# Two-layer transformer trunk with stick-breaking and differential attention on one core

A Trainium2 kernel in Tile, and a series of changes to it. Each change is traced through the code, then its result is given.

The kernel keeps `x` in SBUF and runs two layers of attention and a squared-ReLU feed-forward, with fp32 operands split into high and low `F32R` parts so that `three` matmuls rebuild the product in PSUM. `_Weights` loads weight units through three `raw` slots on the sync queue, splits them on ScalarE and VectorE, and hands `whi`/`wlo` pairs to the matmuls. In attention the generator `dense` writes projection and output matmuls while `attn` writes scores, transposes and value products, and a cost model in Python decides how the two are interleaved in the code. PSUM is divided by tag into `mm` 3, `s` 2, `t` 2 and `o` 1 banks. Order between engines comes from tile dependencies, and slots return when every access to the older tile is done.

## The inputs

The reference program's inputs, by name, type and shape:

~~~text
x: float32 [1, 512, 1024]
w_in: float32 [2, 1024, 3072]
w_o: float32 [2, 1024, 1024]
attn_norm: float32 [2, 1024]
subln_norm: float32 [2, 128]
lam_q1: float32 [2, 64]
lam_k1: float32 [2, 64]
lam_q2: float32 [2, 64]
lam_k2: float32 [2, 64]
mlp_norm: float32 [2, 1024]
w_ff1: float32 [2, 1024, 4096]
w_ff2: float32 [2, 4096, 1024]
final_norm: float32 [1024]
~~~

## The kernel

This version passes the check below.

~~~python
import math
from contextlib import ExitStack
import concourse.bass as bass
import concourse.tile as tile
from concourse import mybir
from concourse.masks import make_identity
from concourse._compat import with_exitstack
F32 = mybir.dt.float32
F32R = mybir.dt.float32r
BF16 = mybir.dt.bfloat16
AF = mybir.ActivationFunctionType
ALU = mybir.AluOpType
AX = mybir.AxisListType
PSUM = bass.MemoryType.PSUM
P = 128
S = 512
D = 1024
L = 2
FF = 4096
KC = D // P
FC = FF // P
HC = FC // 2
EPS = 1e-6
SCALE = 0.125
NEG = -1.0e30
END = 2
MMC = 0.000422
ORDER = ("d0", "w0", "d1", "w1", "d2", "w2", "d3", "w3", "s0", "u0", "s1", "u1", "s2", "u2", "s3", "u3")
LAG2, LAG3, KSB = 2, 3, 7
MTB = 1
RA, RB, DLY_V = (21, 8), (29, 16), 3.5
MAN = ()
_CTX = {}
DLY_R, DLY_D, DLY_S = 3.5, 10.0, 6.0
TAIL, ATT, DENSE, CAP = 6.0, 54.0, 145.0, 0.3
SBQ, SBK, SBV, DFQ, DFK, DFV = (i * 512 for i in range(6))
def _unit_list():
    units = []
    def qk(l, cq, ck, b):
        units.append(("p", l, cq + b * P))
        units.append(("p", l, ck + b * P))
    for l in range(L):
        for item in ORDER:
            b = int(item[1])
            if item[0] == "d":
                units.append(("x", l, b, 0))
                units.append(("x", l, b, 1))
            elif item[0] == "s":
                qk(l, SBQ, SBK, b)
            else:
                units.append(("p", l, (SBV if item[0] == "u" else DFV) + b * P))
        for half in (1, 0):
            for j in range(4):
                units.append(("o", l, half, j))
        for half in range(2):
            for f in range(HC):
                units.append(("1", l, half * HC + f))
            for db in range(KC):
                for s in range(2):
                    units.append(("2", l, half, db, s))
            if (l, half) == (L - 1, 1):
                for f in range(FC - END, FC):
                    units.append(("e", l, f))
    return units
_UNITS = _unit_list()
def _ff2_rows(u):
    n = HC - END if (u[1], u[2]) == (L - 1, 1) else HC
    a = u[2] * HC + u[4] * (n // 2)
    return a, a + n // 2
class _Weights:
    def __init__(self, nc, dram, rawp, splp):
        self.nc, self.dram, self.rawp, self.splp = nc, dram, rawp, splp
        self.loaded = self.split = self.used = 0
        self.raw, self.tiles = {}, {}
        self.depth = 3
    def parts(self, i):
        u = _UNITS[i]
        if u[0] == "2":
            a, b = _ff2_rows(u)
            return [(0, (b - a) * P)]
        return [(0, 1024)]
    def load(self, n):
        while self.loaded < min(n, len(_UNITS)):
            i = self.loaded
            t = self.rawp.tile([P, 1024], F32, tag="raw", name=f"raw{i}")
            for a, b in self.parts(i):
                self.nc.sync.dma_start(t[:, a:b], self.dram[i][:, a:b])
            self.raw[i] = t
            self.loaded += 1
    def split_part(self, i, a, b):
        nc = self.nc
        if i not in self.tiles:
            hi = self.splp.tile([P, 1024], F32R, tag="whi", name=f"whi{i}")
            lo = self.splp.tile([P, 1024], F32R, tag="wlo", name=f"wlo{i}")
            self.tiles[i] = (hi, lo)
        hi, lo = self.tiles[i]
        raw = self.raw[i]
        nc.scalar.activation(hi[:, a:b], raw[:, a:b], AF.Copy)
        nc.vector.tensor_tensor(out=lo[:, a:b], in0=raw[:, a:b], in1=hi[:, a:b].bitcast(F32), op=ALU.subtract)
    def do_split(self, n):
        while self.split < min(n, len(_UNITS)):
            i = self.split
            self.load(i + 1)
            for a, b in self.parts(i):
                self.split_part(i, a, b)
            self.split += 1
            self.load(i + self.depth)
    def next(self, kind):
        i = self.used
        assert _UNITS[i][0] in kind
        self.used += 1
        self.do_split(i + 2)
        return self.tiles.pop(i)
@with_exitstack
def trunk(ctx, tc, xT, w, gains, lamv, cos, sin, out):
    nc = tc.nc
    cp = ctx.enter_context(tc.tile_pool(name="cp", bufs=1))
    wraw = ctx.enter_context(tc.tile_pool(name="wraw", bufs=3))
    wspl = ctx.enter_context(tc.tile_pool(name="wspl", bufs=2))
    ps = ctx.enter_context(tc.tile_pool(name="ps", bufs=2, space=PSUM))
    def bank(tag, name, bufs=2):
        return ps.tile([P, 512], F32, tag=tag, name=name, bufs=bufs)
    if MAN:
        ctx.enter_context(tc.manual_schedule(engines={getattr(mybir.EngineType, e) for e in MAN}))
    W = _Weights(nc, w, wraw, wspl)
    x = cp.tile([P, KC, S], F32, tag="x", name="x")
    g_all = cp.tile([P, 42], F32, tag="g", name="g_all")
    nc.scalar.dma_start(g_all, gains)
    raws = [wraw.tile([P, 1024], F32, tag="raw", name="raw0")]
    for c in range(KC):
        nc.sync.dma_start(x[:, c, :], xT[c])
        if c % 2 == 0:
            nc.sync.dma_start(raws[0][:, c * P : (c + 2) * P], w[0][:, c * P : (c + 2) * P])
    W.raw = {0: raws[0]}
    W.loaded = 1
    W.load(3)
    ident = cp.tile([P, P], F32, tag="ident", name="ident")
    make_identity(nc, ident)
    ones = cp.tile([P, 1], F32, tag="ones", name="ones")
    nc.vector.memset(ones, 1.0)
    mhalf = cp.tile([P, 4], F32, tag="mhalf", name="mhalf")
    nc.vector.memset(mhalf, -0.5)
    edge = cp.tile([P, S], F32, tag="edge", name="edge")
    nc.gpsimd.memset(edge[:, 0:384], 0.0)
    nc.vector.tensor_copy(edge[:, 384:512], ident)
    cos_t = cp.tile([P, S], F32, tag="cos", name="cos_t")
    sin_t = cp.tile([P, S], F32, tag="sin", name="sin_t")
    def gcol(which, l, c):
        i = {"attn": l * 8, "mlp": 16 + l * 8, "final": 32, "sub": 40 + l}[which] + c
        return g_all[:, i : i + 1]
    nlam = cp.tile([P, L], F32, tag="nlam", name="nlam")
    gsub = cp.tile([P, L], F32, tag="gsub", name="gsub")
    h_hi = cp.tile([P, KC, S], F32R, tag="h_hi", name="h_hi")
    h_lo = cp.tile([P, KC, S], F32R, tag="h_lo", name="h_lo")
    ssq = cp.tile([P, S], F32, tag="ssq", name="ssq")
    rcol = cp.tile([P, 4], F32, tag="rcol", name="rcol")
    rbc = cp.tile([P, S], F32, tag="rbc", name="rbc")
    ms = cp.tile([P, 4], F32, tag="ms", name="ms")
    chi = cp.tile([P, 4], F32R, tag="chi", name="chi")
    clo = cp.tile([P, 4], F32, tag="clo", name="clo")
    ones_r = cp.tile([P, 1], F32R, tag="onesr", name="ones_r")
    nc.vector.memset(ones_r.bitcast(F32), 1.0)
    def split(hi, lo, src):
        nc.scalar.activation(hi, src, AF.Copy)
        nc.vector.tensor_tensor(out=lo, in0=src, in1=hi.bitcast(F32), op=ALU.subtract)
    def make_h(c, g):
        nc.scalar.activation(h_hi[:, c, :], x[:, c, :], AF.Copy, scale=g)
        nc.vector.scalar_tensor_tensor(
            out=h_lo[:, c, :], in0=x[:, c, :], scalar=g, in1=h_hi[:, c, :].bitcast(F32),
            op0=ALU.mult, op1=ALU.subtract)
    def add_sq(c, first, sqt, eng=nc.gpsimd, sqe=None):
        if first:
            nc.scalar.activation(ssq, x[:, c, :], AF.Square)
            return
        sq = sqt("sq")
        if sqe is not None:
            sqe.tensor_mul(sq, x[:, c, :], x[:, c, :])
        else:
            nc.scalar.activation(sq, x[:, c, :], AF.Square)
        eng.tensor_tensor(out=ssq, in0=ssq, in1=sq, op=ALU.add)
    def rms_a(src, inv_n, col, name, eng, dgt):
        pt = bank("t", "rs_" + name)
        for j in range(4):
            nc.tensor.matmul(pt[:, j : j + 1], src[:, j * P : (j + 1) * P], ones, start=True, stop=True)
        nc.vector.tensor_scalar(out=ms, in0=pt[:, 0:4], scalar1=inv_n, scalar2=EPS, op0=ALU.mult, op1=ALU.add)
        nc.gpsimd.tensor_tensor(out=col, in0=ms, in1=mhalf, op=ALU.pow)
        nc.vector.tensor_copy(chi, col)
        nc.vector.tensor_sub(clo, col, chi.bitcast(F32))
        dg_hi, dg_lo = dgt("dgh" + name), dgt("dgl" + name)
        idb = ident.unsqueeze(1).to_broadcast([P, 4, P])
        eng.tensor_mul(
            dg_hi.rearrange("p (j t) -> p j t", j=4), idb, chi.bitcast(F32).unsqueeze(2).to_broadcast([P, 4, P]))
        eng.tensor_mul(
            dg_lo.rearrange("p (j t) -> p j t", j=4), idb, clo.unsqueeze(2).to_broadcast([P, 4, P]))
        return dg_hi, dg_lo
    def rms_b(bc, name, dg):
        dg_hi, dg_lo = dg
        pb = bank("t", "rb_" + name)
        nc.tensor.matmul(pb, ones_r.to_broadcast([P, P]), dg_hi, start=True, stop=False)
        nc.tensor.matmul(pb, ones_r.to_broadcast([P, P]), dg_lo, start=False, stop=True)
        nc.scalar.copy(bc, pb)
    def three(pt, a, b, first, last):
        ah, al = a
        bh, bl = b
        nc.tensor.matmul(pt, ah, bh, start=first, stop=False)
        nc.tensor.matmul(pt, ah, bl, start=False, stop=False)
        nc.tensor.matmul(pt, al, bh, start=False, stop=last)
    def hpair(c):
        return h_hi[:, c, :], h_lo[:, c, :]
    def wpair(u, c, n=P):
        return u[0][:, c * n : (c + 1) * n], u[1][:, c * n : (c + 1) * n]
    def block(name, tag="mm"):
        pt = bank(tag, name, 3 if tag == "mm" else 2)
        u = W.next("px" if name[0] == "p" else "1")
        for c in range(KC):
            three(pt, wpair(u, c), hpair(c), c == 0, c == KC - 1)
            yield pt if c == KC - 1 else None
    def constants(a2):
        nc.sync.dma_start(cos_t, cos)
        nc.sync.dma_start(sin_t, sin)
        lam_in = a2.tile([P, L * 4 * 64], F32, tag="t", name="lam_in", bufs=4)
        nc.sync.dma_start(lam_in, lamv.partition_broadcast(P))
        lam4 = lam_in.rearrange("p (l j d) -> p l j d", l=L, j=4)
        lam_pr = a2.tile([P, L, 2, 128], F32, tag="t", name="lam_pr", bufs=4)[:, :, :, 0:64]
        lam_sm = cp.tile([P, L, 2], F32, tag="lamsm", name="lam_sm")
        lam_ex = cp.tile([P, L, 2], F32, tag="lamex", name="lam_ex")
        for l in range(L):
            for m in range(2):
                nc.vector.tensor_mul(lam_pr[:, l, m, :], lam4[:, l, 2 * m, :], lam4[:, l, 2 * m + 1, :])
                nc.vector.tensor_reduce(out=lam_sm[:, l, m : m + 1], in_=lam_pr[:, l, m, :], axis=AX.X, op=ALU.add)
        nc.scalar.activation(lam_ex.rearrange("p l m -> p (l m)"), lam_sm.rearrange("p l m -> p (l m)"), AF.Exp)
        for l in range(L):
            li = 0.8 - 0.6 * math.exp(-0.3 * l)
            nc.vector.tensor_sub(nlam[:, l : l + 1], lam_ex[:, l, 1:2], lam_ex[:, l, 0:1])
            nc.vector.tensor_scalar_add(nlam[:, l : l + 1], nlam[:, l : l + 1], -li)
            nc.vector.tensor_scalar_mul(gsub[:, l : l + 1], gcol("sub", l, 0), 1.0 - li)
    def finale(us, pool):
        ws = [W.next("e") for _ in range(END)]
        for t in range(2):
            tk = slice(256 * t, 256 * t + 256)
            for db in range(KC):
                sqf = pool.tile([P, 256], F32, tag="sqf", name=f"sqf{t}{db}")
                pt = bank("mm", f"fe{t}{db}", 3)[:, 0:256]
                for f in range(END):
                    three(pt, wpair(ws[f], db), [r[:, tk] for r in us[f]], f == 0, f == END - 1)
                nc.vector.tensor_add(x[:, db, tk], x[:, db, tk], pt)
                if db == 0:
                    nc.scalar.activation(ssq[:, tk], x[:, db, tk], AF.Square)
                else:
                    nc.scalar.activation(sqf[:, 0:256], x[:, db, tk], AF.Square)
                    nc.vector.tensor_add(ssq[:, tk], ssq[:, tk], sqf[:, 0:256])
                nc.scalar.activation(x[:, db, tk], x[:, db, tk], AF.Copy, scale=gcol("final", 0, db))
        for t in range(2):
            tk = slice(256 * t, 256 * t + 256)
            pt = bank("t", f"rs_f{t}")
            for j in range(2):
                sl = slice(256 * t + j * P, 256 * t + j * P + P)
                nc.tensor.matmul(pt[:, j : j + 1], ssq[:, sl], ones, start=True, stop=True)
            m = pool.tile([P, 2], F32, tag="fm", name=f"fm{t}")
            r = pool.tile([P, 2], F32, tag="fr", name=f"fr{t}")
            nc.vector.tensor_scalar(out=m, in0=pt[:, 0:2], scalar1=1.0 / D, scalar2=EPS, op0=ALU.mult, op1=ALU.add)
            nc.gpsimd.tensor_tensor(out=r, in0=m, in1=mhalf[:, 0:2], op=ALU.pow)
            pb = bank("s", f"rb_f{t}")
            for j in range(2):
                nc.tensor.matmul(
                    pb[:, j * P : (j + 1) * P], r[:, j : j + 1].to_broadcast([P, P]), ident, start=True, stop=True)
            nc.scalar.copy(rbc[:, tk], pb[:, 0:256])
            for c in range(0, KC, 2):
                y = pool.tile([P, 2, 256], F32, tag="y", name=f"y{t}{c}", bufs=4)
                for k in range(2):
                    eng = nc.gpsimd if (c, k) in ((0, 1), (4, 0), (6, 1)) else nc.vector
                    eng.tensor_mul(y[:, k, :], x[:, c + k, tk], rbc[:, tk])
                nc.sync.dma_start(out[c : c + 2, :, tk].rearrange("c p t -> p c t"), y)
    for l in range(L):
        with ExitStack() as actx:
            ap_ = actx.enter_context(tc.tile_pool(name=f"at{l}", bufs=1))
            a2 = actx.enter_context(tc.tile_pool(name=f"a2{l}", bufs=2))
            md_hi = ap_.tile([P, 4, S], F32R, tag="mdh", name=f"mdh{l}")
            md_lo = ap_.tile([P, 4, S], F32R, tag="mdl", name=f"mdl{l}")
            vs = ap_.tile([P, 4, 8, P], F32R, tag="vs", name=f"vs{l}")
            vd_hi = ap_.tile([P, 4, 512], F32R, tag="vdh", name=f"vdh{l}")
            vd_lo = ap_.tile([P, 4, 512], F32R, tag="vdl", name=f"vdl{l}")
            ms_hi, ms_lo = vd_hi, vd_lo
            zt = []
            for i in range(2):
                zh = ap_.tile([P, 512], F32R, tag=f"zh{i}", name=f"zh{l}_{i}")
                zl = ap_.tile([P, 512], F32R, tag=f"zl{i}", name=f"zl{l}_{i}")
                nc.gpsimd.memset(zh[:, 0:128].bitcast(F32), 0.0)
                nc.gpsimd.memset(zl[:, 0:128].bitcast(F32), 0.0)
                zt.append((zh, zl))
            zn = [0]
            def tt(name):
                return a2.tile([P, S], F32, tag="t", name=name, bufs=4)
            def tr(name):
                return a2.tile([P, S], F32R, tag="hl", name=name, bufs=4)
            if l == 0:
                for c in range(KC):
                    if c % 2 == 0:
                        W.split_part(0, c * P, (c + 2) * P)
                    make_h(c, gcol("attn", 0, c))
                W.split = 1
                for c in range(KC):
                    add_sq(c, c == 0, tt, nc.vector, nc.gpsimd if c % 2 else None)
                constants(a2)
            def evict_v(pt, kind, b, which):
                t = tt(f"tv{l}{kind}{b}")
                nc.vector.tensor_mul(t, pt, rbc)
                def rest():
                    tv = bank("t", f"vT{l}{kind}{b}")
                    for tb in range(4):
                        nc.tensor.transpose(tv[:, tb * P : (tb + 1) * P], t[:, tb * P : (tb + 1) * P], ident)
                    if kind == "u":
                        hi, lo = (vs[:, :, 2 * b : 2 * b + 2, a : a + 64] for a in (0, 64))
                        src = tv.rearrange("p (t h e) -> p t h e", t=4, h=2)
                    else:
                        hi, lo = (v[:, :, b * P : (b + 1) * P] for v in (vd_hi, vd_lo))
                        src = tv.rearrange("p (t e) -> p t e", t=4)
                    nc.scalar.activation(hi, src, AF.Copy)
                    nc.vector.tensor_tensor(out=lo, in0=src, in1=hi.bitcast(F32), op=ALU.subtract)
                    ready[("vs" if kind == "u" else "vd", b)] = clock[0] + 1.5
                defer(DLY_V, rest)
            stacks = {}
            dgs = {}
            heads = {}
            later = []
            def defer(delay, fn):
                later.append((clock[0] + delay, fn))
                later.sort(key=lambda e: e[0])
            def stack_tiles(kind, b, which):
                nm = f"{l}{kind}{b}{which}"
                out = [a2.tile([P, 2, S], F32R, tag="st" + which, name="st" + nm)]
                if which == "k":
                    out.append(a2.tile([64, 2, S], F32R, tag="kl", name="kl" + nm))
                stacks[(kind, b, which)] = out
                return out
            def move(dst, src):
                nc.sync.dma_start(dst.bitcast(F32), src.bitcast(F32))
            def evict_s(pt, kind, b, which):
                nm = f"{l}{kind}{b}{which}"
                t = tt("t" + nm)
                nc.vector.scalar_tensor_tensor(
                    out=t, in0=pt, scalar=SCALE if which == "q" else 1.0, in1=rbc, op0=ALU.mult, op1=ALU.mult)
                hi, lo = tr("h" + nm), tr("l" + nm)
                split(hi, lo, t)
                st = stack_tiles(kind, b, which)
                for m in range(2):
                    r = slice(64 * m, 64 * m + 64)
                    move(st[0][0:64, m, :], hi[r, :])
                    move(st[0][64:128, m, :], (lo if which == "q" else hi)[r, :])
                    if which == "k":
                        move(st[1][:, m, :], lo[r, :])
                if which == "k":
                    ready[(kind, b)] = clock[0] + DLY_S
            def evict_d(pt, kind, b, which):
                nm = f"{l}{kind}{b}{which}"
                u, v = tt("u" + nm), tt("v" + nm)
                nc.vector.tensor_mul(u, pt, cos_t)
                nc.vector.tensor_mul(v, pt, sin_t)
                if which == "q":
                    heads[("x", b)] = (u, v)
                    return
                u1, v1 = heads.pop(("x", b))
                def rest():
                    nc.gpsimd.tensor_sub(u1, u1, v)
                    nc.gpsimd.tensor_add(v1, v1, u)
                    q, = stack_tiles(kind, b, "q")
                    k, kl = stack_tiles(kind, b, "k")
                    for j, o in enumerate((u1, v1)):
                        hi, lo = tr(f"h{nm}{j}"), tr(f"l{nm}{j}")
                        split(hi, lo, o)
                        d0 = slice(32 * j, 32 * j + 32)
                        d1 = slice(64 + 32 * j, 64 + 32 * j + 32)
                        for m in range(2):
                            rq = slice(32 * m, 32 * m + 32)
                            rk = slice(64 + 32 * m, 64 + 32 * m + 32)
                            move(q[d0, m, :], hi[rq, :])
                            move(q[d1, m, :], lo[rq, :])
                            move(kl[d0, m, :], lo[rk, :])
                            nc.scalar.activation(k[d0, m, :], o[rk, :], AF.Copy)
                            nc.scalar.activation(k[d1, m, :], o[rk, :], AF.Copy)
                    ready[(kind, b)] = clock[0] + DLY_D
                defer(DLY_R, rest)
            def scores(pt, st, m, i):
                wd = P * (i + 1)
                wp = max(wd, 256)
                q = st["q"][0]
                k, kl = st["k"]
                qs = slice(i * P, (i + 1) * P)
                nc.tensor.matmul(pt[:, 0:wp], q[:, m, qs], k[:, m, 0:wp], start=True, stop=False)
                nc.tensor.matmul(pt[:, 0:wp], q[0:64, m, qs], kl[:, m, 0:wp], start=False, stop=True)
            def s1_sb(u):
                b, m, half = u["b"], u["m"], u["half"]
                st = {w: stacks[("s", b, w)] for w in "qk"}
                u["w"] = []
                for i in (2 * half, 2 * half + 1):
                    wd = P * (i + 1)
                    nm = f"{l}s{b}{m}{i}"
                    pt = bank("s", "S" + nm)
                    scores(pt, st, m, i)
                    keep = a2.tile([P, S], F32, tag="ks", name="keep" + nm, bufs=KSB)
                    sig = a2.tile([P, S], F32, tag="ks", name="sig" + nm, bufs=KSB)
                    C = a2.tile([P, S + 1], F32, tag="C", name="C" + nm)
                    nc.scalar.activation(keep[:, 0:wd], pt[:, 0:wd], AF.Sigmoid, scale=-1.0)
                    nc.scalar.activation(sig[:, 0:wd], pt[:, 0:wd], AF.Sigmoid)
                    nc.gpsimd.memset(C[:, wd : wd + 1], 0.0)
                    nc.vector.tensor_tensor_scan(
                        out=C[:, 0:wd][:, ::-1], data0=keep[:, 0:wd][:, ::-1], data1=edge[:, S - wd : S][:, ::-1],
                        initial=0.0, op0=ALU.mult, op1=ALU.add)
                    nc.gpsimd.tensor_mul(sig[:, 0:wd], sig[:, 0:wd], C[:, 1 : wd + 1])
                    u["w"].append(sig)
                    yield max(wd, 256) * 2 * MMC
            def s1_df(u):
                b, half = u["b"], u["half"]
                st = {w: stacks[("d", b, w)] for w in "qk"}
                u["w"] = []
                for i in (2 * half, 2 * half + 1):
                    wd = P * (i + 1)
                    nm = f"{l}d{b}{i}"
                    sm = a2.tile([P, 6], F32, tag="sm", name="sm" + nm, bufs=4)
                    pr = []
                    both = bank("s", f"S{nm}") if wd <= 256 else None
                    for m in range(2):
                        pt = bank("s", f"S{nm}{m}") if both is None else both[:, 256 * m : 256 * m + 256]
                        scores(pt, st, m, i)
                        p = a2.tile([P, S], F32, tag="ks", name=f"p{nm}{m}", bufs=KSB)
                        if both is None:
                            nc.vector.memset(pt[0:64, wd - 64 : wd], NEG)
                            nc.vector.tensor_reduce(
                                out=sm[:, m : m + 1], in_=pt[:, 0:wd], axis=AX.X, op=ALU.max, negate=True)
                        elif m == 1:
                            nc.vector.memset(both.rearrange("p (m k) -> p m k", m=2)[0:64, :, wd - 64 : wd], NEG)
                            nc.vector.tensor_reduce(
                                out=sm[:, 0:2], in_=both.rearrange("p (m k) -> p m k", m=2)[:, :, 0:wd],
                                axis=AX.X, op=ALU.max, negate=True)
                        pr.append((p, pt))
                        if both is None or m == 1:
                            for mm, (pp, ss) in enumerate(pr):
                                if both is None and mm < m:
                                    continue
                                nc.scalar.activation(
                                    pp[:, 0:wd], ss[:, 0:wd], AF.Exp, bias=sm[:, mm : mm + 1],
                                    accum_out=sm[:, 2 + mm : 3 + mm])
                        if m == 0 and both is None:
                            yield max(wd, 256) * 2 * MMC
                    pr = [pp for pp, _ in pr]
                    nc.vector.reciprocal(sm[:, 4:6], sm[:, 2:4])
                    nc.vector.tensor_mul(sm[:, 5:6], sm[:, 5:6], nlam[:, l : l + 1])
                    nc.gpsimd.tensor_mul(pr[0][:, 0:wd], pr[0][:, 0:wd], sm[:, 4:5].to_broadcast([P, wd]))
                    nc.vector.scalar_tensor_tensor(
                        out=pr[0][:, 0:wd], in0=pr[1][:, 0:wd], scalar=sm[:, 5:6], in1=pr[0][:, 0:wd],
                        op0=ALU.mult, op1=ALU.add)
                    u["w"].append(pr[0])
                    yield max(wd, 256) * (2 if both is None else 4) * MMC
            def s2(u):
                half = u["half"]
                nm = f"{l}{u['kind']}{u['b']}{u['m']}{half}"
                u["wT"] = {}
                for bk in range(half + 1):
                    zed = bk == half
                    pt = bank("t", f"T{nm}{bk}")
                    for kk in (1, 0):
                        kb = 2 * bk + kk
                        for qi in range(2):
                            if kb > 2 * half + qi:
                                continue
                            off = (1 - kk) * 256 + qi * P
                            nc.tensor.transpose(pt[:, off : off + P], u["w"][qi][:, kb * P : (kb + 1) * P], ident)
                    if zed:
                        zh, zl = zt[zn[0] % 2]
                        zn[0] += 1
                        a = 128
                    else:
                        zh = a2.tile([P, 512], F32R, tag="fh", name="fh" + nm, bufs=1)
                        zl = a2.tile([P, 512], F32R, tag="fl", name="fl" + nm, bufs=1)
                        a = 0
                    split(zh[:, a:512], zl[:, a:512], pt[:, a:512])
                    if not zed:
                        yield 0.44
                    for kk in range(2):
                        u["wT"][2 * bk + kk] = (
                            zh[:, (1 - kk) * 256 : (2 - kk) * 256], zl[:, (1 - kk) * 256 : (2 - kk) * 256])
                yield 0.33
            def s3(u):
                half, b, m, kind = u["half"], u["b"], u["m"], u["kind"]
                key = (kind, b, m)
                if half == 0:
                    heads[key] = bank("o", f"O{l}{kind}{b}{m}", 1)
                o = heads[key][:, half * 256 : half * 256 + 256]
                n = 2 * half + 2
                for kb in range(n):
                    wh, wl = u["wT"][kb]
                    if kind == "s":
                        v = vs[:, kb, 2 * b + m, :]
                        nc.tensor.matmul(o, v, wh, start=(kb == 0), stop=False)
                        nc.tensor.matmul(o, v, wl, start=False, stop=(kb == n - 1))
                    else:
                        three(o, (vd_hi[:, kb, b * P : (b + 1) * P], vd_lo[:, kb, b * P : (b + 1) * P]), (wh, wl),
                              kb == 0, kb == n - 1)
                    if kb % 2 and kb < n - 1:
                        yield 2 * 256 * (2 if kind == "s" else 3) * MMC
                if half == 1:
                    o = heads.pop(key)
                    if kind == "s":
                        if m == 0:
                            heads[("mt", b)] = a2.tile([P, S], F32, tag="mt", name=f"mt{l}{b}", bufs=MTB)
                        mt = heads[("mt", b)]
                        oc = tt(f"oc{l}{b}{m}")[0:64, :]
                        nc.scalar.copy(oc, o[64:128, :])
                        nc.vector.tensor_add(mt[64 * m : 64 * m + 64, :], o[0:64, :], oc)
                        if m == 1:
                            split(ms_hi[:, b, :], ms_lo[:, b, :], mt)
                    else:
                        os_ = a2.tile([P, S], F32, tag="mt", name=f"os{l}{b}", bufs=MTB)
                        sqo = tt(f"sqo{l}{b}")
                        nc.scalar.activation(sqo, o, AF.Square)
                        nc.scalar.activation(os_, o, AF.Copy, scale=gsub[:, l : l + 1])
                        rc = a2.tile([P, 4], F32, tag="rc", name=f"rc{l}{b}")
                        late.append((b, os_, sqo, rc))
                yield 2 * 256 * (2 if kind == "s" else 3) * MMC
            units = []
            for b in range(4):
                for half in range(2):
                    units.append({"kind": "d", "b": b, "m": 0, "half": half})
            for b in range(4):
                for m in range(2):
                    for half in range(2):
                        units.append({"kind": "s", "b": b, "m": m, "half": half})
            ready = {}
            clock = [0.0]
            def ok(key):
                return ready.get(key, 1e9) <= clock[0]
            late = []
            def start_norm():
                b, os_, sqo, rc = late[0]
                dgs[b] = rms_a(sqo, 1.0 / P, rc, f"d{l}{b}", nc.gpsimd, tr)
                return 0.43
            def finish():
                b, os_, _, _ = late.pop(0)
                rb = tt(f"rb{l}{b}")
                rms_b(rb, f"d{l}{b}", dgs[b])
                nc.gpsimd.tensor_mul(os_, os_, rb)
                split(md_hi[:, b, :], md_lo[:, b, :], os_)
                return 0.43
            def attn():
                n = len(units)
                stage = 0
                for i in range(n + LAG3):
                    stage = stage + 1 if late else 0
                    if i < n:
                        u = units[i]
                        while not ok((u["kind"], u["b"])):
                            yield 0
                        yield from (s1_sb if u["kind"] == "s" else s1_df)(u)
                    if stage == 1:
                        yield start_norm()
                    if 0 <= i - LAG2 < n:
                        yield from s2(units[i - LAG2])
                    if stage == 2:
                        yield finish()
                        stage = 0
                    if 0 <= i - LAG3 < n:
                        while not ok(("v" + units[i - LAG3]["kind"], units[i - LAG3]["b"])):
                            yield 0
                        yield from s3(units[i - LAG3])
            def wo(half):
                for j in range(4):
                    u = W.next("o")
                    for dd in range(2):
                        db = 2 * j + dd
                        pt = bank("mm", f"wo{l}{half}{db}", 3)
                        for e in range(4):
                            a = u[0][:, e * 256 + dd * P : e * 256 + dd * P + P]
                            b_ = u[1][:, e * 256 + dd * P : e * 256 + dd * P + P]
                            mh, ml = (md_hi, md_lo) if half else (ms_hi, ms_lo)
                            three(pt, (a, b_), (mh[:, e, :], ml[:, e, :]), e == 0, e == 3)
                            if e < 3:
                                yield 3 * 0.216
                        nc.vector.tensor_add(x[:, db, :], x[:, db, :], pt)
                        if half == 0:
                            make_h(db, gcol("mlp", l, db))
                            add_sq(db, db == 0, tt)
                        yield 3 * 0.216
            def dense():
                step, held = 0, []
                for item in ORDER:
                    kind, b = item[0], int(item[1])
                    for which in ("qk" if kind in "ds" else "v"):
                        name = f"p{l}{kind}{b}{which}"
                        for pt in block(name, "s" if step == 24 else "mm"):
                            step += 1
                            if step == RA[l]:
                                dgs["a"] = rms_a(ssq, 1.0 / D, rcol, f"a{l}", nc.vector, tr)
                            if step == RB[l]:
                                rms_b(rbc, f"a{l}", dgs["a"])
                                nc.vector.tensor_mul(cos_t, cos_t, rbc)
                                nc.vector.tensor_mul(sin_t, sin_t, rbc)
                            yield 3 * 0.216
                        held.append((pt, kind, b, which))
                        if step >= RB[l]:
                            for args in held:
                                {"w": evict_v, "u": evict_v, "s": evict_s, "d": evict_d}[args[1]](*args)
                            held = []
                yield from wo(1)
            at = attn()
            done = spent = credit = 0.0
            live = True
            for cost in dense():
                done += cost
                clock[0] = done + spent
                while later and later[0][0] <= clock[0]:
                    later.pop(0)[1]()
                credit = min(credit + cost * (ATT - spent) / max(DENSE - TAIL - done, 1.0), CAP)
                while live and credit > 0:
                    c = next(at, None)
                    if c is None:
                        live = False
                    elif c == 0:
                        credit = 0.0
                    else:
                        spent += c
                        credit -= c
            left = 0.0
            clock[0] = 1e8
            for c in at:
                left += c
            print("attn", l, "dense", done, "spent", spent, "left", left)
            for _ in wo(0):
                pass
        with ExitStack() as fctx:
            fp = fctx.enter_context(tc.tile_pool(name=f"ff{l}", bufs=20))
            f2 = fctx.enter_context(tc.tile_pool(name=f"f2{l}", bufs=2))
            last = l == L - 1
            if not last:
                nc.sync.dma_start(cos_t, cos)
                nc.sync.dma_start(sin_t, sin)
            def ft(name):
                return f2.tile([P, S], F32, tag="sq", name=name)
            def ftr(name):
                return f2.tile([P, S], F32R, tag="dg", name=name)
            def evict_u(pt, half, f, us):
                t = f2.tile([P, S], F32, tag="t", name=f"ft{l}{half}{f}")
                uu = f2.tile([P, S], F32, tag="u", name=f"fu{l}{half}{f}")
                hi = fp.tile([P, S], F32R, tag="uh", name=f"uh{l}{half}{f}")
                lo = fp.tile([P, S], F32R, tag="ul", name=f"ul{l}{half}{f}")
                nc.vector.scalar_tensor_tensor(out=t, in0=pt, scalar=0.0, in1=rbc, op0=ALU.max, op1=ALU.mult)
                nc.scalar.activation(uu, t, AF.Square)
                split(hi, lo, uu)
                us.append((hi, lo))
            for half in range(2):
                us = []
                for f in range(HC):
                    step = 0
                    for pt in block(f"f{l}_{half}_{f}"):
                        if half == 0 and (f, step) == (0, 6):
                            dg = rms_a(ssq, 1.0 / D, rcol, f"m{l}", nc.vector, ftr)
                        if half == 0 and (f, step) == (1, 4):
                            rms_b(rbc, f"m{l}", dg)
                        step += 1
                    if half == 0 and f == 0:
                        first = pt
                        continue
                    for pt, f in ([(first, 0), (pt, 1)] if (half, f) == (0, 1) else [(pt, f)]):
                        evict_u(pt, half, f, us)
                fin = last and half == 1
                n = HC - END if fin else HC
                for db in range(KC):
                    pt = bank("mm", f"f2_{l}{half}{db}", 3)
                    for s in range(2):
                        u = W.next("2")
                        for f in range(n // 2):
                            g = s * (n // 2) + f
                            three(pt, wpair(u, f), us[g], g == 0, g == n - 1)
                    nc.vector.tensor_add(x[:, db, :], x[:, db, :], pt)
                    if half == 1 and not last:
                        make_h(db, gcol("attn", l + 1, db))
                        add_sq(db, db == 0, ft)
                if fin:
                    finale(us[n:], f2)
def _layout(inputs):
    import numpy as np
    w_in, w_o, w1, w2 = (np.asarray(inputs[k]) for k in ("w_in", "w_o", "w_ff1", "w_ff2"))
    wu = np.zeros((len(_UNITS), P, 1024), np.float32)
    for i, u in enumerate(_UNITS):
        kind, l = u[0], u[1]
        if kind == "p":
            blk = w_in[l, :, u[2] : u[2] + P]
        elif kind == "x":
            c = [cb + P * u[2] + 64 * m + 32 * u[3] for cb in (DFQ, DFK) for m in range(2)]
            blk = np.concatenate([w_in[l, :, a : a + 32] for a in c], 1)
        elif kind == "o":
            blk = w_o[l, 512 * u[2] : 512 * u[2] + 512, 256 * u[3] : 256 * u[3] + 256]
        elif kind == "e":
            blk = w2[l, u[2] * P : u[2] * P + P]
        elif kind == "1":
            blk = w1[l, :, P * u[2] : P * u[2] + P]
        else:
            a, b = _ff2_rows(u)
            blk = w2[l, a * P : b * P, P * u[3] : P * u[3] + P]
        n = blk.shape[1]
        m = blk.size // P
        wu[i, :, :m] = blk.reshape(-1, P, n).transpose(1, 0, 2).reshape(P, m)
    x = np.asarray(inputs["x"])
    xT = np.ascontiguousarray(x.reshape(S, KC, P).transpose(1, 2, 0))
    an, mn, fn, sn = (np.asarray(inputs[k]) for k in ("attn_norm", "mlp_norm", "final_norm", "subln_norm"))
    gains = np.concatenate([an.reshape(L * KC, P), mn.reshape(L * KC, P), fn.reshape(KC, P), sn], 0)
    lam = np.stack([np.asarray(inputs[k]) for k in ("lam_q1", "lam_k1", "lam_q2", "lam_k2")], 1)
    inv = (1.0 / (np.float32(10000.0) ** (np.arange(0, 64, 2, dtype=np.float32) / np.float32(64)))).astype(np.float32)
    ang = (np.arange(S, dtype=np.float32)[None, :] * inv[:, None]).astype(np.float64)
    cs, sn_ = np.cos(ang).astype(np.float32), np.sin(ang).astype(np.float32)
    return {
        "xT": xT,
        "w": wu,
        "gains": np.ascontiguousarray(gains.T),
        "lamv": np.ascontiguousarray(lam.reshape(-1)),
        "cos": np.concatenate([cs * np.float32(SCALE)] * 2 + [cs] * 2, 0),
        "sin": np.concatenate([sn_ * np.float32(SCALE)] * 2 + [sn_] * 2, 0),
    }
def kernel(**inputs):
    import numpy as _np
    import concourse.bacc as _bacc
    import concourse.tile as _tile
    from concourse import mybir as _mybir
    from concourse.bass_utils import run_bass_kernel_spmd as _run
    nc = _bacc.Bacc("TRN2", target_bir_lowering=False, num_devices=1)
    laid = _layout(inputs)
    arrays, args = {}, []
    for name, a in laid.items():
        arrays[f"in_{name}"] = a
        args.append(nc.dram_tensor(f"in_{name}", a.shape, _mybir.dt.from_np(a.dtype), kind="ExternalInput").ap())
    args.append(nc.dram_tensor("out_xT", (KC, P, S), F32, kind="ExternalOutput").ap())
    with _tile.TileContext(nc, **_CTX) as tc:
        trunk(tc, *args)
    r = _run(nc, [arrays], core_ids=[0])
    y = r.results[0]["out_xT"]
    return _np.ascontiguousarray(y.transpose(2, 0, 1)).reshape(1, S, D)
~~~

## The check

Each version is built for the chip and then run in the instruction-level simulator with its race detector on. The run must end, and the outputs must be finite and agree with the reference within bounds. A version can fail by a data race (a PSUM bank conflict among them), a semaphore race, a deadlock, NaN or inf, wrong values, a read of memory that it has not written, or a refusal by the build. The simulator fills memory that was never written with NaN and refuses most reads of bytes that still belong to an earlier tile. Tile gives a tile its slot at its first write; tiles of one tag take their slots in the order in which the code first writes them, while other ready work may be reordered; a deadlock over slots is found when the kernel is built.

## Change 1, to the kernel above

This one passes the check and is taken as given; a later change starts from it.

~~~diff
--- before.py
+++ after.py
@@ -143,6 +143,11 @@
     edge = cp.tile([P, S], F32, tag="edge", name="edge")
     nc.gpsimd.memset(edge[:, 0:384], 0.0)
     nc.vector.tensor_copy(edge[:, 384:512], ident)
+    ind = cp.tile([1, P], BF16, tag="ind", name="ind")
+    nc.vector.memset(ind[:, 0:64], 1.0)
+    nc.vector.memset(ind[:, 64:128], 0.0)
+    neg = cp.tile([1, 64], BF16, tag="neg", name="neg")
+    nc.vector.memset(neg, NEG)
     cos_t = cp.tile([P, S], F32, tag="cos", name="cos_t")
     sin_t = cp.tile([P, S], F32, tag="sin", name="sin_t")
     def gcol(which, l, c):
~~~

## Change 2, to the kernel above

~~~diff
--- before.py
+++ after.py
@@ -450,7 +450,7 @@
                         out=pr[0][:, 0:wd], in0=pr[1][:, 0:wd], scalar=sm[:, 5:6], in1=pr[0][:, 0:wd],
                         op0=ALU.mult, op1=ALU.add)
                     u["w"].append(pr[0])
-                    yield max(wd, 256) * (2 if both is None else 4) * MMC
+                    yield max(wd, 256) * 2 * MMC
             def s2(u):
                 half = u["half"]
                 nm = f"{l}{u['kind']}{u['b']}{u['m']}{half}"
~~~

The change lowers the cost that `s1_df` yields at its end for the tiles that share the `both` bank, from a factor of 4 to 2. Two things are to be checked: whether `finish` has written all of `md_hi` and `md_lo` before `wo(1)` reads them, and whether the new pacing lets the two-slot `stq`, `stk` and `kl` tiles be released before later blocks take their slots.

The 24 projection blocks yield eight steps of `3 * 0.216` each, so `wo(1)` first reads `md_hi` and `md_lo` at step 193. `finish` for `b` = 3 stands in trip `i` = 12 of `attn`, and all work up to and including it now costs 28.1. In layer 0 `("d", 0)` is ready at step 54. Each unblocked step then adds 0.33 to 0.40 of credit, cut only where `CAP` binds. `ok` holds `attn` during steps 70–82 for `d2` and 98–104 for `d3`. Carrying `spent` forward, `finish` for `b` = 3 is emitted at step 148, 45 steps ahead of its reader. Layer 1 evicts its first blocks at step 16 instead of 32 and starts sooner.

Each third stack takes the slot of the first. In layer 0, last score read against first write of the successor, by step: `d0` 58 and `d2` 68; `d1` 65 and `d3` 92; `d2` 91 and `s0` 104; `d3` 114 and `s1` 128; `s0` 140 and `s2` 152; `s1` 161 and `s3` 176. The releasing reads of `stq`, `stk` and `kl` always stand earlier in the code.

Verdict: it passes the check.

Result: the version passed the check.

## Change 3, on top of change 1

~~~diff
--- before.py
+++ after.py
@@ -29,9 +29,9 @@
 LAG2, LAG3, KSB = 2, 3, 7
 MTB = 1
 RA, RB, DLY_V = (21, 8), (29, 16), 3.5
-MAN = ()
-_CTX = {}
-DLY_R, DLY_D, DLY_S = 3.5, 10.0, 6.0
+MAN = ("PE",)
+_CTX = dict(schedule_with_timeline_sim=True)
+DLY_R, DLY_D, DLY_S = 3.5, 8.0, 5.0
 TAIL, ATT, DENSE, CAP = 6.0, 54.0, 145.0, 0.3
 SBQ, SBK, SBV, DFQ, DFK, DFV = (i * 512 for i in range(6))
 def _unit_list():
@@ -385,7 +385,7 @@
                             nc.scalar.activation(k[d1, m, :], o[rk, :], AF.Copy)
                     ready[(kind, b)] = clock[0] + DLY_D
                 defer(DLY_R, rest)
-            def scores(pt, st, m, i):
+            def scores(pt, st, m, i, mask):
                 wd = P * (i + 1)
                 wp = max(wd, 256)
                 q = st["q"][0]
@@ -401,7 +401,7 @@
                     wd = P * (i + 1)
                     nm = f"{l}s{b}{m}{i}"
                     pt = bank("s", "S" + nm)
-                    scores(pt, st, m, i)
+                    scores(pt, st, m, i, False)
                     keep = a2.tile([P, S], F32, tag="ks", name="keep" + nm, bufs=KSB)
                     sig = a2.tile([P, S], F32, tag="ks", name="sig" + nm, bufs=KSB)
                     C = a2.tile([P, S + 1], F32, tag="C", name="C" + nm)
@@ -423,31 +423,17 @@
                     nm = f"{l}d{b}{i}"
                     sm = a2.tile([P, 6], F32, tag="sm", name="sm" + nm, bufs=4)
                     pr = []
-                    both = bank("s", f"S{nm}") if wd <= 256 else None
                     for m in range(2):
-                        pt = bank("s", f"S{nm}{m}") if both is None else both[:, 256 * m : 256 * m + 256]
-                        scores(pt, st, m, i)
+                        pt = bank("s", f"S{nm}{m}")
+                        scores(pt, st, m, i, True)
                         p = a2.tile([P, S], F32, tag="ks", name=f"p{nm}{m}", bufs=KSB)
-                        if both is None:
-                            nc.vector.memset(pt[0:64, wd - 64 : wd], NEG)
-                            nc.vector.tensor_reduce(
-                                out=sm[:, m : m + 1], in_=pt[:, 0:wd], axis=AX.X, op=ALU.max, negate=True)
-                        elif m == 1:
-                            nc.vector.memset(both.rearrange("p (m k) -> p m k", m=2)[0:64, :, wd - 64 : wd], NEG)
-                            nc.vector.tensor_reduce(
-                                out=sm[:, 0:2], in_=both.rearrange("p (m k) -> p m k", m=2)[:, :, 0:wd],
-                                axis=AX.X, op=ALU.max, negate=True)
-                        pr.append((p, pt))
-                        if both is None or m == 1:
-                            for mm, (pp, ss) in enumerate(pr):
-                                if both is None and mm < m:
-                                    continue
-                                nc.scalar.activation(
-                                    pp[:, 0:wd], ss[:, 0:wd], AF.Exp, bias=sm[:, mm : mm + 1],
-                                    accum_out=sm[:, 2 + mm : 3 + mm])
-                        if m == 0 and both is None:
+                        nc.vector.tensor_reduce(
+                            out=sm[:, m : m + 1], in_=pt[:, 0:wd], axis=AX.X, op=ALU.max, negate=True)
+                        nc.scalar.activation(
+                            p[:, 0:wd], pt[:, 0:wd], AF.Exp, bias=sm[:, m : m + 1], accum_out=sm[:, 2 + m : 3 + m])
+                        pr.append(p)
+                        if m == 0:
                             yield max(wd, 256) * 2 * MMC
-                    pr = [pp for pp, _ in pr]
                     nc.vector.reciprocal(sm[:, 4:6], sm[:, 2:4])
                     nc.vector.tensor_mul(sm[:, 5:6], sm[:, 5:6], nlam[:, l : l + 1])
                     nc.gpsimd.tensor_mul(pr[0][:, 0:wd], pr[0][:, 0:wd], sm[:, 4:5].to_broadcast([P, wd]))
@@ -455,7 +441,7 @@
                         out=pr[0][:, 0:wd], in0=pr[1][:, 0:wd], scalar=sm[:, 5:6], in1=pr[0][:, 0:wd],
                         op0=ALU.mult, op1=ALU.add)
                     u["w"].append(pr[0])
-                    yield max(wd, 256) * (2 if both is None else 4) * MMC
+                    yield max(wd, 256) * 2 * MMC
             def s2(u):
                 half = u["half"]
                 nm = f"{l}{u['kind']}{u['b']}{u['m']}{half}"
~~~

The change puts PE under `manual_schedule`, turns on `schedule_with_timeline_sim`, shortens `DLY_D` and `DLY_S`, gives `scores` a `mask` argument, and removes the shared `both` bank and the `NEG` memsets. Two things are to be checked: whether PE's written order can complete with the available PSUM banks and tile slots, and whether masked entries of `pt` hold `NEG` before `tensor_reduce` and `Exp` read them.

The PSUM tags use `mm` 3, `s` 2, `t` 2 and `o` 1, eight banks in all. A third `s` bank waits for the `Exp` of an earlier score, which runs on ScalarE and needs a `ks` slot. Before `s2` of unit `i - 2` runs, the two older units hold 4 `ks` tiles, the current unit holds one finished and two in work: 7, equal to `KSB`. No matmul waits for a later one, so PE's order completes.

For query tile `i` the keys `wd - 64` to `wd - 1` are later than all of rows 0 to 63. The version it starts from overwrote that 64 × 64 corner with `NEG` by `nc.vector.memset`. Those lines are gone. `scores(pt, st, m, i, True)` passes `mask`, but the body of `scores` is its two matmuls, which give `pt[:, 0:wp]` plain products of `q` and `k`.

`tensor_reduce` therefore takes its maximum over the corner too, and `Exp` adds its terms to `accum_out`. The entries are written and finite, so nothing becomes NaN. Half of all queries in every differential head attend to 64 forbidden keys, and their outputs are wrong.

Verdict: it gives wrong values.

Result: the version gave wrong values.

~~~text
output 0 (1, 512, 1024): relative error 4.975e-01 (under 2e-2 is asked for); farthest at (0, 4, 298): 8.994111061096191 for -2.916306495666504
~~~

## Change 4, to the kernel above

~~~diff
--- before.py
+++ after.py
@@ -126,13 +126,14 @@
     x = cp.tile([P, KC, S], F32, tag="x", name="x")
     g_all = cp.tile([P, 42], F32, tag="g", name="g_all")
     nc.scalar.dma_start(g_all, gains)
-    raws = [wraw.tile([P, 1024], F32, tag="raw", name="raw0")]
+    raws = [wraw.tile([P, 1024], F32, tag="raw", name=f"raw{i}") for i in range(2)]
     for c in range(KC):
         nc.sync.dma_start(x[:, c, :], xT[c])
         if c % 2 == 0:
-            nc.sync.dma_start(raws[0][:, c * P : (c + 2) * P], w[0][:, c * P : (c + 2) * P])
-    W.raw = {0: raws[0]}
-    W.loaded = 1
+            for i in range(2):
+                nc.sync.dma_start(raws[i][:, c * P : (c + 2) * P], w[i][:, c * P : (c + 2) * P])
+    W.raw = dict(enumerate(raws))
+    W.loaded = 2
     W.load(3)
     ident = cp.tile([P, P], F32, tag="ident", name="ident")
     make_identity(nc, ident)
@@ -173,11 +174,8 @@
             nc.scalar.activation(ssq, x[:, c, :], AF.Square)
             return
         sq = sqt("sq")
-        if sqe is not None:
-            sqe.tensor_mul(sq, x[:, c, :], x[:, c, :])
-        else:
-            nc.scalar.activation(sq, x[:, c, :], AF.Square)
-        eng.tensor_tensor(out=ssq, in0=ssq, in1=sq, op=ALU.add)
+        nc.scalar.activation(sq, x[:, c, :], AF.Square)
+        nc.gpsimd.tensor_tensor(out=ssq, in0=ssq, in1=sq, op=ALU.add)
     def rms_a(src, inv_n, col, name, eng, dgt):
         pt = bank("t", "rs_" + name)
         for j in range(4):
~~~

The change loads `raws[0]` and `raws[1]` in pieces interleaved with `x`, and makes `add_sq` square on `nc.scalar` and accumulate on `nc.gpsimd` for every caller. Two things are to be checked: whether `W.raw` and `W.loaded` describe two fully loaded tiles when `split_part` reads them, and whether each `sq` tile and the running `ssq` are ordered across the scalar and GPSIMD engines.

For `c` = 0, 2, 4 and 6 the loop loads 256 columns of `raws[0]` and 256 of `raws[1]`, so each gets all 1024. `dict(enumerate(raws))` maps units 0 and 1, and `W.loaded = 2` makes `W.load(3)` fetch unit 2 alone: three tiles for the three `raw` slots. The four `split_part(0, ...)` calls read unit 0, and the first `W.next` reaches `do_split(2)`, which reads columns 0:1024 of unit 1. Only afterwards does `load(4)` ask for unit 3, in the slot whose reads of unit 0 stand earlier. Both tiles are complete when read.

In `add_sq`, ScalarE writes `ssq` for the first chunk and a fresh `sq` for each of the other seven; GpSimd reads `sq` and `ssq` and writes `ssq`. These are tracked read-after-write edges with semaphores. A `sq` slot, four under tag `t` or two under tag `sq`, returns after its add. All operands are in SBUF, and by the Trainium skill, "GPSIMD Engine Reference", core k serves partitions 16k to 16k+15 of each instruction, so every add after the first reads the sum its own core wrote. The adds chain in order, and `rms_a` follows them.

Verdict: it passes the check.

Result: the version passed the check.
